# A change to a kernel

A Trainium2 kernel in raw Bass for eight cores. Each change is traced through the code before it is run; then its result is given, and at the end why.

## The inputs

From the reference program:

~~~python
D_MODEL = 2048
BATCH = 2
SEQ = 4096
DEPTH = 1
HEAD_DIM = 128
HEADS_PER_GROUP = 8
DILATED_GROUPS = ((128, 1), (512, 4), (2048, 16))
N_ATTN_GROUPS = len(DILATED_GROUPS)
ATTN_QKV = N_ATTN_GROUPS * HEADS_PER_GROUP * HEAD_DIM
ATTN_OUT = HEADS_PER_GROUP * HEAD_DIM
BLK = 128
ROPE_THETA = 500000.0
ROT_DIM = HEAD_DIM // 4
POOL_SIZES = (2, 4, 8, 16)
POOL_WIDTH = D_MODEL // 2
POOL_GROUP = POOL_WIDTH // len(POOL_SIZES)
IN_COLS = 3 * ATTN_QKV + ATTN_OUT + 2 * POOL_WIDTH + 2 * D_MODEL
NORM_EPS = 1e-6
kernel_name = "hybrid_dilated_attn_pool_gated_merge"
def setup_inputs(seed: int = 0) -> dict:
    key = jax.random.key(seed)
    ks = jax.random.split(key, 12)
    f = jnp.float32
    x = jax.random.normal(ks[0], (BATCH, SEQ, D_MODEL), f)
    norm_gain = 1.0 + 0.02 * jax.random.normal(ks[1], (D_MODEL,), f)
    w_in = jax.random.normal(ks[2], (D_MODEL, IN_COLS), f) * D_MODEL ** -0.5
    b_gates = 0.02 * jax.random.normal(ks[3], (2 * D_MODEL,), f)
    q_norm_gain = 1.0 + 0.02 * jax.random.normal(ks[4], (HEAD_DIM,), f)
    k_norm_gain = 1.0 + 0.02 * jax.random.normal(ks[5], (HEAD_DIM,), f)
    pool_maps = jax.random.normal(ks[6], (len(POOL_SIZES), POOL_GROUP, POOL_GROUP), f) * POOL_GROUP ** -0.5
    pool_scale = 1.0 + 0.1 * jax.random.normal(ks[7], (POOL_WIDTH,), f)
    w_branch_attn = jax.random.normal(ks[8], (ATTN_OUT, D_MODEL), f) * ATTN_OUT ** -0.5
    w_branch_pool = jax.random.normal(ks[9], (POOL_WIDTH, D_MODEL), f) * POOL_WIDTH ** -0.5
    w_out = jax.random.normal(ks[10], (D_MODEL, D_MODEL), f) * D_MODEL ** -0.5
    return {"x": x, "norm_gain": norm_gain, "w_in": w_in, "b_gates": b_gates,
            "q_norm_gain": q_norm_gain, "k_norm_gain": k_norm_gain,
            "pool_maps": pool_maps, "pool_scale": pool_scale,
            "w_branch_attn": w_branch_attn, "w_branch_pool": w_branch_pool, "w_out": w_out}
~~~

## The kernel

This version passes the check below. Parts that the changes do not touch are left out, as marked.

~~~python
import numpy as np
import concourse.bass as bass
import concourse.mybir as mybir
from concourse.bass_utils import run_bass_kernel_spmd
from contextlib import ExitStack
F32 = mybir.dt.float32
BF16 = mybir.dt.bfloat16
AF = mybir.ActivationFunctionType
ALU = mybir.AluOpType
D = 2048
KC = 16
TOWN = 1024
THALO = 2048
NTOK = TOWN + THALO
SEQ = 4096
EPS = 1e-6
NHEAD = 8
SQ128 = float(np.sqrt(128.0))
PRE = 16
UW = PRE + TOWN
CQ, CK, CV, CZA, CU, CZP, CG = 0, 3072, 6144, 9216, 10240, 11264, 12288
C_QG, C_KG, C_PS, C_BG, C_IC = 0, 1, 2, 10, 42
NCST = 42 + 64
M_A, M_B, M_C = 0, 512, 1024
NMSK = 1536
T_G = (0, 1152, 2688)
NTAB = 1152 + 1536 + 3072
SEQ_G = ((1, 2, 0), (2, 1, 0), (1, 2, 0), (2, 1, 0))
UNITS = [(g, 2 * hp + i, n == 0, n == 2) for hp in range(4) for n, g in enumerate(SEQ_G[hp]) for i in range(2)]
TILES = [("o", i) for i in range(9)] + [("h", i) for i in (14, 13, 12)] + [("h", i) for i in range(12)]
U_PARTS = ((0, 347), (347, 347), (694, 346))
NV = (9, 12, 24)
def qk_parts(g, kind):
    own = [("o", 0, 512), ("o", 512, 512)]
    if kind == "q":
        return own
    return {0: [("h", 1920, 128)], 1: [("h", 1536, 512)], 2: [("h", 512 * m, 512) for m in range(4)]}[g] + own
def rope_cuts(g, kind):
    if kind == "q":
        return [(0, 1024)]
    return {0: [(0, 640), (640, 1152)], 1: [(0, 768), (768, 1536)], 2: [(0, 1024), (1024, 2048), (2048, 3072)]}[g]
GATES = {1: 0, 2: 2, 3: 3}
START = [
# ... lines 44 to 55 left out
SMALL = {
# ... lines 57 to 71 left out
def cut_needs(g, kind, c):
    if kind == "q":
        return 1
    return {0: (1, 2), 1: (2, 2), 2: (3, 3, 5)}[g][c]
def order():
    steps = []
    def project(key, between=None):
        for part in range(4):
            steps.append(("mm", key, part))
            steps.extend((between or {}).get(part + 1, ()))
    def front(j):
        return [("sq", j), ("sc", j)]
    def spelled(s):
        if s[0] == "t":
            return [("turn",) + s[1:], ("ev",) + s[1:]]
        return front(s[1]) if s[0] == "f" else [("map",) + s[1:]]
# ... lines 88 to 105 left out
        for blk in (2 * gq, 2 * gq + 1):
# ... lines 107 to 128 left out
    at = {}
    def put(i, quarter, *what):
        at.setdefault((i, quarter), []).extend(what)
# ... lines 132 to 135 left out
    for i, key in enumerate(row):
        put(i, 4, ("end", key))
        if key[0] == "qk":
            u, kind, c = key[1:]
            short = row[i + 1][0] == "qk" and UNITS[row[i + 1][1]][0] == 0 and row[i + 1][2:] == ("k", 0)
            put(i + 1, 4 if short else 2, ("nrm", key))
            g = UNITS[u][0]
            cuts = [n for n in range(len(rope_cuts(g, kind))) if cut_needs(g, kind, n) == c]
            for n in cuts:
                rope = (u, kind, n)
                if g == 2 and kind == "k":
                    put(i + (1, 1, 1)[n], (2, 2, 4)[n], ("rope0",) + rope)
                    put(i + (3, 3, 3)[n], (1, 4, 1)[n], ("rope1",) + rope)
                elif kind == "k":
                    put(i + 1, 4 if short else 2, ("rope0",) + rope)
                    put(i + (2, 3)[n], (4, 1)[n], ("rope1",) + rope)
                else:
                    put(i + 1, 3, ("rope0",) + rope)
                    put(i + 2, 3, ("rope1",) + rope)
# ... lines 155 to 168 left out
    for i, key in enumerate(row):
# ... lines 170 to 184 left out
    def load(src, row, *keys, slot=None):
        if slot is None:
            slot, ctr[0] = ctr[0] % 4, ctr[0] + 1
        loads.append((src, row, slot, keys[-1]))
        for k in keys:
            of.setdefault(k, len(loads) - 1)
    for blk in range(2):
# ... lines 192 to 195 left out
        for blk in (2 * gq, 2 * gq + 1):
# ... lines 197 to 211 left out
    def gate(db):
        for w in range(2):
            load("in", CG + w * D + 128 * db, ("g", db, w, 0), ("g", db, w, 1))
# ... lines 215 to 222 left out
    return loads, of
ZE = ((0, PRE, 512 - PRE), (1, PRE, 512), (0, 512, 512), (0, TOWN, PRE), (1, PRE + 512, 512))
RING = {"pp": 3, "psc": 2, "pnd": 2, "rr": 2, "sq": 2, "E": 3, "pt": 2, "rot": 2}
def taken(step):
    what = step[0]
    if what == "mm" and step[2] == 0:
        return [("psc" if step[1][0] == "ze" and step[1][1] > 2 else "pp", step[1])]
    if what == "end" and step[1][0] in ("zp", "za"):
        return [("rr", step[1])]
    if what == "end" and step[1][0] == "qk":
        return [("sq", step[1])]
    if what == "nrm":
        return [("rr", step[1])]
    if what == "map":
        return [("psc", step)] + ([("pt", step)] if step[2] == 0 else [])
    if what == "y":
        return [("pnd" if step[3] else "psc", step)]
    ring = {"gain": ("pp",), "turn": ("pnd",), "zfin": ("rr",), "s": ("psc", "E"), "p": ("pnd",), "rope0": ("rot",)}
    return [(r, step) for r in ring.get(what, ())]
def emptied(ring, key):
    what = key[0]
# ... lines 244 to 255 left out
        return {"zfin": ("v_zs", ("ze",) + key[1:]), "zp": ("v_pt", ("map",) + key[1:]), "qk": ("v_ks", key),
                "za": ("v_aT", key)}[what]
    if ring == "sq":
        return "ps", key
    if ring == "E":
        return "pv", ("p",) + key[1:]
    if ring == "pt":
        return "d_pt", key[:2]
    return "v_rope", ("rope1",) + key[1:]
def ring_slots(steps):
    slot, before, held = {}, {}, {r: [] for r in RING}
    for step in steps:
        for ring, key in taken(step):
            n = len(held[ring])
            held[ring].append(key)
            slot[ring, key] = n % RING[ring]
            before[ring, key] = held[ring][n - RING[ring]] if n >= RING[ring] else None
    return slot, before
class Counts:
    def __init__(self, known):
        self.known, self.noted, self.total = known, {}, {}
    def up(self, name, key, by):
        self.total[name] = self.total.get(name, 0) + by
        self.noted[name, key] = self.total[name]
        return by
    def on(self, name, key):
        return self.known[name, key] if self.known else 1
SIGNALS = (["pp", "tp", "ps", "sc", "pv", "y", "o"]
# ... lines 284 to 290 left out
def build_program(known=None):
    nc = bass.Bass("TRN2", target_bir_lowering=False)
    xh = nc.dram_tensor("xh", [NTOK, D], F32, kind="ExternalInput").ap()
    w_in = nc.dram_tensor("w_in", [128 * 128, KC * 128], F32, kind="ExternalInput").ap()
    w_y = nc.dram_tensor("w_y", [16 * 128, 16 * 128], F32, kind="ExternalInput").ap()
    w_out = nc.dram_tensor("w_out", [4 * 128, KC * 512], F32, kind="ExternalInput").ap()
    pmaps = nc.dram_tensor("pmaps", [128, 8 * 256], F32, kind="ExternalInput").ap()
    gain = nc.dram_tensor("gain", [1, D], F32, kind="ExternalInput").ap()
    cst_d = nc.dram_tensor("cst", [128, NCST], F32, kind="ExternalInput").ap()
    msk_d = nc.dram_tensor("msk", [128, NMSK], F32, kind="ExternalInput").ap()
    tab_d = nc.dram_tensor("tab", [64, NTAB], F32, kind="ExternalInput").ap()
    out_d = nc.dram_tensor("out", [TOWN, D], F32, kind="ExternalOutput").ap()
    pt_d = nc.dram_tensor("pt_spill", [128, 8 * TOWN], BF16, kind="Internal").ap()
    steps = order()
    loads, load_of = weight_loads()
    slot, before = ring_slots(steps)
    C = Counts(known)
    with ExitStack() as es:
# ... lines 309 to 311 left out
        def place(name, shape, dt, at=None):
            nbytes = int(np.prod(shape[1:])) * (4 if dt == F32 else 2)
            if at is None:
                at = top[0]
                top[0] += ((nbytes + 31) // 32) * 32
            assert at + nbytes <= limit, (name, at, nbytes, limit)
            return nc.alloc_sbuf_tensor_at("s_" + name, shape, dt, offset=at)
        class Zone:
            def __init__(self, at, size):
                self.at, self.end = at, at + size
            def put(self, name, shape, dt):
                t = place(name, shape, dt, at=self.at)
                self.at += ((int(np.prod(shape[1:])) * (4 if dt == F32 else 2) + 31) // 32) * 32
                assert self.at <= self.end, (name, self.at, self.end)
                return t
# ... lines 327 to 330 left out
        aT_at = top[0]
# ... lines 332 to 338 left out
        cst = place("cst", [128, NCST], F32)
        ones = place("ones", [128, 128], BF16)
        halfb = place("halfb", [128, 32], F32)
        sq_t = [place(f"sq{i}", [128, 512], BF16) for i in range(2)]
        rr_t = [place(f"rr{i}", [128, 512], F32) for i in range(2)]
        R_at = top[0]
        R_size = limit - R_at
# ... lines 346 to 362 left out
        zB = Zone(R_at, R_size)
# ... lines 364 to 367 left out
        E_t = [zB.put(f"E{i}", [128, 512], BF16) for i in range(3)]
        ND_t = [zB.put(f"ND{i}", [128, 2, TOWN], F32) for i in range(2)]
        zB.at = max(zB.at, R_at + 5 * 4 * D)
        vS1 = zB.put("vSb", [128, 12, 256], BF16)
        kS[0] = zB.put("kS0", [128, 3072], BF16)
        qS[0] = zB.put("qS0", [128, 1024], BF16)
        rot_t[1] = zB.put("rot1", [64, 1024], BF16)
        rot_t[0] = zB.put("rot0", [64, 1024], BF16)
        vS_t = [vS1, vS2]
        zC = Zone(R_at, R_size)
        mT = zC.put("mT", [128, KC, TOWN], BF16)
        wo = [zC.put("wo0", [128, KC, 512], BF16), None, None, None]
# ... lines 380 to 391 left out
        def psb(name):
            return es.enter_context(nc.psum_tensor("p_" + name, [128, 512], F32))
        pp_t = [psb(f"pp{i}") for i in range(3)]
        pS = psb("pS")
        psc_t = [psb(f"psc{i}") for i in range(2)]
        pnd_t = [psb(f"pnd{i}") for i in range(2)]
        tp_t = [p[:, :].bitcast(BF16) for p in pnd_t]
        bank = {"pp": pp_t, "psc": psc_t, "pnd": pnd_t}
        sem = {k: es.enter_context(nc.semaphore("s_" + k)) for k in SIGNALS}
        def on(name, key):
            return sem[name], C.on(name, key)
        def up(name, key, by=1):
            return sem[name], C.up(name, key, by)
        def free(ring, key):
            held = before[ring, key]
            return None if held is None else on(*emptied(ring, held))
        def held_in(key):
            ring = "psc" if key[0] == "ze" and key[1] > 2 else "pp"
            return bank[ring][slot[ring, key]]
        def columns(key):
            what = key[0]
            if what == "u":
                blk, p = key[1:]
                lo, n = U_PARTS[p] if blk > 1 else (128 * p - 128, 144 if p == 8 else 128)
                return "o", lo, n
            if what == "ze":
                return ("o",) + ZE[key[1]][1:]
            if what == "qk":
                side, lo, n = qk_parts(UNITS[key[1]][0], key[2])[key[3]]
                return side, lo + (PRE if side == "o" else 0), n
            return "o", PRE + 512 * key[-1], 512
# ... lines 423 to 436 left out
        def stored(u, kind, i):
            g = UNITS[u][0]
            t = kS[u % 2] if kind == "k" else qS[u % 2]
            side, lo, n = qk_parts(g, kind)[i]
            if g == 0:
                c0 = (lo - 1920 if side == "h" else 128 + lo) if kind == "k" else lo
                return t[:, c0:c0 + n], 1
            if g == 1:
                t4 = t[:, 0:1536 if kind == "k" else 1024].rearrange("p (r l) -> p r l", r=4)
                c0 = 128 * i
                return t4[:, :, c0:c0 + 128], 4
            if side == "h":
                return t[:, 0:2048].rearrange("p (r l) -> p r l", r=16)[:, :, lo // 16:lo // 16 + 32], 16
            own = t[:, 2048:3072] if kind == "k" else t[:, 0:1024]
            return own.rearrange("p (r l) -> p r l", r=8)[:, :, lo // 8:lo // 8 + 64], 8
        def spread(ap2, q):
            return ap2 if q == 1 else ap2.rearrange("p (l r) -> p r l", r=q)
        MASK = {"A": mskb[:, M_A:M_A + 512], "B": mskb[:, M_B:M_B + 512], "C": mskb[:, M_C:M_C + 512]}
        def batch(u, b):
            g, h = UNITS[u][0], UNITS[u][1]
            ks, qs = kS[u % 2], qS[u % 2]
            vs = vS_t[u // 2 % 2][:, :, 128 * (h % 2):128 * (h % 2) + 128]
            sc, pv = [], []
            if g == 0:
                for qq in range(2):
                    i, e0 = 2 * b + qq, qq * 256
                    q_ap = qs[:, 128 * i:128 * i + 128]
                    sc.append((ks[:, 128 * i:128 * i + 128], q_ap, e0, 128))
                    sc.append((ks[:, 128 * i + 128:128 * i + 256], q_ap, e0 + 128, 128))
                    pv.append((qq * 128, [(vs[:, i, :], e0, 0, 128), (vs[:, i + 1, :], e0 + 128, 0, 128)]))
                return sc, MASK["A" if b == 0 else "B"], pv
            if g == 1:
                ks3 = ks[:, 0:1536].rearrange("p (r l) -> p r l", r=4)
                qs3 = qs[:, 0:1024].rearrange("p (r l) -> p r l", r=4)
                for qq in range(2):
                    e0 = qq * 256
                    q_ap = qs3[:, b, 128 * qq:128 * qq + 128]
                    sc.append((ks3[:, b, 128 * qq:128 * qq + 128], q_ap, e0, 128))
                    sc.append((ks3[:, b, 128 * qq + 128:128 * qq + 256], q_ap, e0 + 128, 128))
                    pv.append((qq * 128, [(vs[:, 3 * b + qq, :], e0, 0, 128), (vs[:, 3 * b + qq + 1, :], e0 + 128, 0, 128)]))
                return sc, MASK["A"], pv
            ksh = ks[:, 0:2048].rearrange("p (r l) -> p r l", r=16)
            kso = ks[:, 2048:3072].rearrange("p (r l) -> p r l", r=8)
            qs3 = qs[:, 0:1024].rearrange("p (r l j) -> p r j l", r=8, j=2)
            for pq in range(2):
                pi, e0 = b + 4 * pq, pq * 256
                sc.append((ksh[:, pi, :], qs3[:, pi, 0, :], e0, 64))
                sc.append((ksh[:, pi + 8, :], qs3[:, pi, 1, :], e0 + 64, 64))
                sc.append((kso[:, pi, :], qs3[:, pi, :, :], e0 + 128, 128))
                pv.append((64 * pq, [(vs[:, 16 + pi, :], e0 + 128, None, 128), (vs[:, pi, :], e0, 0, 64),
                                     (vs[:, pi + 8, :], e0 + 64, 128, 64)]))
            return sc, MASK["C"], pv
        def sums(u, b, bank_ap):
            g, NDs = UNITS[u][0], ND_t[UNITS[u][1] % 2]
            if g == 0:
                return NDs[:, :, 256 * b:256 * b + 256], bank_ap.rearrange("p (w c) -> p w c", w=2)
            if g == 1:
                return (NDs[:].rearrange("p w (l r) -> p w r l", r=4)[:, :, b, :],
                        bank_ap.rearrange("p (w c) -> p w c", w=2))
            return (NDs[:].rearrange("p w (l s b) -> p w s b l", s=4, b=4)[:, :, :, b, :],
                    bank_ap.rearrange("p (w s l) -> p w s l", w=2, s=4))
        def rows_of(u, kind):
            return kS[u % 2] if kind == "k" else qS[u % 2]
        def rope_table(u, kind, c, row):
            g = UNITS[u][0]
            c0, c1 = rope_cuts(g, kind)[c]
            if g == 1 and kind == "q":
                return tab[row:row + 32, T_G[1]:T_G[2]].rearrange("p (r l) -> p r l", r=4)[:, :, 128:384]
            t0 = T_G[g] + c0 + (0 if kind == "k" else {0: 128, 2: 2048}[g])
            return tab[row:row + 32, t0:t0 + c1 - c0]
        def x_buffer(j):
            return j % 4 if j < 9 else (j - 8) % 3
        def pe_program(t):
            v_of = {}
            def quarter(key, part):
                what = key[0]
                ring = "psc" if what == "ze" and key[1] > 2 else "pp"
                P = held_in(key)
                _, _, ws, _ = loads[load_of[key]]
                if part == 0:
                    if free(ring, key):
                        t.wait_ge(*free(ring, key))
                    t.wait_ge(*on(f"d_w{ws}", load_of[key]))
                    if what == "v":
                        t.wait_ge(*on(f"d_w{ws + 1}", load_of[key] + 1))
                if what == "v":
# ... lines 523 to 525 left out
                    if part == 0 and pair == 0 and n == 0:
                        t.wait_ge(*on("a_tp", ("turn", 11, 0)))
                        t.wait_ge(*on("v_tp", ("turn", 11, 1)))
                        t.wait_ge(*on("a_h16", 0))
                    if part == 0 and pair == 0 and n == 1:
                        t.wait_ge(*on("a_tp", ("turn", 23, 0)))
                        t.wait_ge(*on("v_tp", ("turn", 23, 1)))
                    c = part // 2
                    if 2 * pair + c >= len(v_of[n]):
# ... lines 535 to 556 left out
            for step in steps:
# ... lines 558 to 581 left out
                elif what == "map":
# ... lines 583 to 590 left out
                    P = psc_t[slot["psc", step]]
                    for k2 in range(2):
                        ins = t.matmul(P[:], lhsT=pm[:, 2 * gq + k2, 128 * half:128 * half + 128],
                                       rhs=dT[:, 2 * gq + k2, 512 * m:512 * m + 512], start=k2 == 0, stop=k2 == 1)
                    ins.then_inc(*up("sc", step))
                elif what == "nrm":
                    key = step[1]
                    n = columns(key)[2]
                    t.wait_ge(*on("a_sq", key))
                    if nrm_before[key]:
                        t.wait_ge(*on("a_rr", ("ln", nrm_before[key])))
                    t.matmul(pS[:, 0:n], lhsT=ones[:], rhs=sq_t[slot["sq", key]][:, 0:n], start=True,
                             stop=True).then_inc(*up("ps", key))
                elif what == "s":
                    u, b = step[1:]
                    if free("psc", step):
                        t.wait_ge(*free("psc", step))
                    if b == 0:
                        t.wait_ge(*on("v_rope", ("rope1", u, "q", 0)))
                    P = psc_t[slot["psc", step]]
                    for k_ap, q_ap, e0, n in batch(u, b)[0]:
                        ins = t.matmul(P[:, e0:e0 + n], lhsT=k_ap, rhs=q_ap, start=True, stop=True)
                    ins.then_inc(*up("sc", step))
                elif what == "p":
                    u, b = step[1:]
                    t.wait_ge(*free("pnd", step))
                    t.wait_ge(*on("v_E", (u, b)))
                    if b == 0 and u % 2 == 0:
                        t.wait_ge(*on("a_v", ("v", u // 2, (NV[UNITS[u][0]] - 1) // 2)))
                    P = pnd_t[slot["pnd", step]]
                    E = E_t[slot["E", ("s", u, b)]]
                    for c0, jobs in batch(u, b)[2]:
                        for of_ones in range(2):
                            for ji, (v_ap, e0, oc, n) in enumerate(jobs):
                                if oc is None:
# ... lines 626 to 630 left out
                                ins = t.matmul(o_ap, lhsT=ones[:] if of_ones else v_ap, rhs=E[:, e0:e0 + n],
                                               start=ji == 0, stop=ji == len(jobs) - 1)
                    ins.then_inc(*up("pv", step))
                elif what == "y":
                    db, m, br = step[1:]
# ... lines 636 to 648 left out
                elif what == "o":
# ... lines 650 to 658 left out
                    P = (pp_t + [pS])[n % 4]
                    for db in range(KC):
                        if n == 0 and db == KC - 1:
                            t.wait_ge(*on("v_mT", KC - 1))
                        ins = t.matmul(P[:], lhsT=mT[:, db, 128 * tt:128 * tt + 128], rhs=wo[cg][:, db, :],
                                       start=db == 0, stop=db == KC - 1)
                    ins.then_inc(*up("o", n))
        normed = [s[1] for s in steps if s[0] == "nrm"]
        nrm_before = {k: (normed[i - 1] if i else None) for i, k in enumerate(normed)}
        def act_program(a):
            def silu(key, P, n, ready):
                R = rr_t[slot["rr", key]][:, 0:n]
                if free("rr", key):
                    a.wait_ge(*free("rr", key))
                a.wait_ge(*ready)
                a.activation(out=R, in_=P, func=AF.Exp, scale=-1.0).then_inc(*up("a_si", (key, 0)))
                a.wait_ge(*on("a_si", (key, 0)))
                a.activation(out=R, in_=R, func=AF.Ln, bias=1.0).then_inc(*up("a_si", (key, 1)))
                a.wait_ge(*on("a_si", (key, 1)))
                a.activation(out=R, in_=R, func=AF.Exp, scale=-1.0).then_inc(*up("a_si", (key, 2)))
            a.dma_start(out=grow[:], in_=gain).then_inc(*up("d_gr", 0, 16))
            a.wait_ge(*on("v_one", "ones"))
            a.activation(out=halfb[:, 0:1], in_=ones[:, 0:1], func=AF.Square).then_inc(*up("a_hb", 0))
            for step in steps:
# ... lines 683 to 729 left out
                elif what == "end" and step[1][0] == "v":
                    key = step[1]
                    n, pair = key[1:]
                    k = min(2, NV[UNITS[2 * n][0]] - 2 * pair)
                    a.wait_ge(*on("pp", key))
                    if n == 0 and pair == 0:
                        a.wait_ge(*on("v_dT", 7))
                    if n > 1 and pair == 0:
                        a.wait_ge(*on("pv", ("p", 2 * n - 3, 3)))
                    a.copy(out=vS_t[n % 2][:, 2 * pair:2 * pair + k, :],
                           in_=held_in(key)[:, 0:256 * k].rearrange("p (t c) -> p t c", c=256)).then_inc(*up("a_v", key))
                elif what == "end" and step[1][0] == "qk":
                    key = step[1]
                    n = columns(key)[2]
                    a.wait_ge(*on("pp", key))
                    if free("sq", key):
                        a.wait_ge(*free("sq", key))
                    a.activation(out=sq_t[slot["sq", key]][:, 0:n], in_=held_in(key)[:, 0:n],
                                 func=AF.Square).then_inc(*up("a_sq", key))
                elif what == "nrm":
                    key = step[1]
                    n = columns(key)[2]
                    R = rr_t[slot["rr", key]][:, 0:n]
                    a.wait_ge(*free("rr", key))
                    a.wait_ge(*on("ps", key))
                    a.activation(out=R, in_=pS[:, 0:n], func=AF.Ln,
                                 bias=float(128 * EPS)).then_inc(*up("a_rr", ("ln", key)))
                    a.wait_ge(*on("a_rr", ("ln", key)))
                    a.activation(out=R, in_=R, func=AF.Exp, scale=-0.5).then_inc(*up("a_rr", key))
                elif what == "s":
                    u, b = step[1:]
                    if u == 0 and b == 0:
                        a.wait_ge(*on("tp", ("turn", 23, 1)))
                    if free("E", step):
                        a.wait_ge(*free("E", step))
                    a.wait_ge(*on("sc", step))
                    a.activation(out=E_t[slot["E", step]][:], in_=psc_t[slot["psc", step]][:], func=AF.Exp,
                                 scale=SQ128).then_inc(*up("a_E", step))
                elif what == "p" and UNITS[step[1]][2]:
                    u, b = step[1:]
                    h = UNITS[u][1]
                    if b == 0 and h > 1:
                        a.wait_ge(*on("v_aT", ("za", h - 2, 1)))
                    a.wait_ge(*on("pv", step))
                    o_ap, i_ap = sums(u, b, pnd_t[slot["pnd", step]][:])
                    a.copy(out=o_ap, in_=i_ap).then_inc(*up("a_nd", step))
                elif what == "inv":
                    h = step[1]
                    den = ND_t[h % 2][:, 1, :]
                    a.wait_ge(*on("v_nd", ("p", last_unit[h], 3)))
                    a.activation(out=den, in_=den, func=AF.Ln).then_inc(*up("a_in", (h, 0)))
                    a.wait_ge(*on("a_in", (h, 0)))
                    a.activation(out=den, in_=den, func=AF.Exp, scale=-1.0).then_inc(*up("a_in", (h, 1)))
# ... lines 783 to 804 left out
        def dve_program(v):
# ... lines 806 to 828 left out
            def spread_gain(q):
                step = ("gain", q)
                v.wait_ge(*on("pp", step))
                v.tensor_copy(out=gb[:, 512 * q:512 * q + 512],
                              in_=pp_t[slot["pp", step]][:]).then_inc(*up("v_gb", step))
# ... lines 834 to 836 left out
            for step in steps:
# ... lines 838 to 878 left out
                elif what == "end" and step[1][0] in ("zp", "za"):
                    key = step[1]
                    R = rr_t[slot["rr", key]]
                    v.wait_ge(*on("a_si", (key, 2)))
                    v.tensor_tensor(out=R[:], in0=held_in(key)[:], in1=R[:], op=ALU.mult).then_inc(*up("v_z", key))
                elif what == "map":
# ... lines 885 to 889 left out
                    v.wait_ge(*(on("v_zs", ("ze", 4)) if eb < 2 else on("v_z", ("zp", eb, m))))
                    v.wait_ge(*on("sc", step))
                    v.scalar_tensor_tensor(out=pt_t[slot["pt", ("map", eb, 0)]][:, ms],
                                           in0=psc_t[slot["psc", step]][:],
                                           scalar=cst[:, C_PS + eb:C_PS + eb + 1], in1=s_ap, op0=ALU.mult,
                                           op1=ALU.mult).then_inc(*up("v_pt", step))
                elif what == "nrm":
                    key = step[1]
                    u, kind, i = key[1:]
                    n = columns(key)[2]
                    o_ap, q = stored(u, kind, i)
                    gcol = C_KG if kind == "k" else C_QG
                    if u == 0 and kind == "q" and i == 0:
                        v.wait_ge(*on("d_pt0", ("map", 6)))
                        v.wait_ge(*on("d_pt1", ("map", 7)))
                    if u == 1 and kind == "k" and i == 0:
                        v.wait_ge(*on("tp", ("turn", 23, 1)))
                    if u > 1 and kind == "k" and i == 0:
                        v.wait_ge(*on("sc", ("s", u - 2, 3)))
                    v.wait_ge(*on("a_rr", key))
                    v.scalar_tensor_tensor(out=o_ap, in0=spread(held_in(key)[:, 0:n], q), scalar=cst[:, gcol:gcol + 1],
                                           in1=spread(rr_t[slot["rr", key]][:, 0:n], q), op0=ALU.mult,
                                           op1=ALU.mult).then_inc(*up("v_ks", key))
                elif what == "rope1":
                    u, kind, c = step[1:]
# ... lines 915 to 918 left out
                    def shaped(x):
                        return x.rearrange("p (r l) -> p r l", r=4) if g == 1 and kind == "q" else x
# ... lines 921 to 927 left out
                    v.tensor_tensor(out=shaped(R[0:32, 0:n]), in0=shaped(R[32:64, 0:n]), in1=rope_table(u, kind, c, 32),
                                    op=ALU.mult).then_inc(*up("v_rope", (step, 0)))
                    v.tensor_tensor(out=o_ap, in0=o_ap, in1=rope_table(u, kind, c, 0),
                                    op=ALU.mult).then_inc(*up("v_rope", (step, 1)))
                    v.wait_ge(*on("v_rope", (step, 1)))
                    v.tensor_tensor(out=o_ap, in0=o_ap, in1=shaped(R[0:32, 0:n]),
                                    op=ALU.add).then_inc(*up("v_rope", step))
                elif what == "s":
                    u, b = step[1:]
                    E = E_t[slot["E", step]]
                    if u == 0 and b == 0:
                        v.wait_ge(*on("d_msk", 0))
                    v.wait_ge(*on("a_E", step))
                    v.tensor_tensor(out=E[:], in0=E[:], in1=batch(u, b)[1], op=ALU.mult).then_inc(*up("v_E", (u, b)))
                elif what == "p" and not UNITS[step[1]][2]:
                    u, b = step[1:]
                    if b == 0:
                        p = unit_before[u]
                        v.wait_ge(*on("a_nd" if UNITS[p][2] else "v_nd", ("p", p, 3)))
                    v.wait_ge(*on("pv", step))
                    o_ap, i_ap = sums(u, b, pnd_t[slot["pnd", step]][:])
                    v.tensor_tensor(out=o_ap, in0=i_ap, in1=o_ap, op=ALU.add).then_inc(*up("v_nd", step))
                elif what == "inv":
                    h = step[1]
                    v.wait_ge(*on("a_in", (h, 1)))
                    v.tensor_tensor(out=ND_t[h % 2][:, 0, :], in0=ND_t[h % 2][:, 0, :], in1=ND_t[h % 2][:, 1, :],
                                    op=ALU.mult).then_inc(*up("v_in", h))
                elif what == "zm":
                    h, m = step[1:]
                    key = ("za", h, m)
                    ms = slice(512 * m, 512 * m + 512)
                    v.wait_ge(*on("v_in", h))
                    v.wait_ge(*on("v_z", key))
                    v.tensor_tensor(out=aT[:, h, ms], in0=ND_t[h % 2][:, 0, ms], in1=rr_t[slot["rr", key]][:],
                                    op=ALU.mult).then_inc(*up("v_aT", key))
                    if h == 5 and m == 1:
                        v.wait_ge(*on("a_hb", 0))
# ... lines 965 to 987 left out
        def free_pt(step):
            held = before["pt", step]
            return on(f"d_pt{slot['pt', step]}", ("map", held[1]))
        def pool_program(g):
            def weights(i):
                src, row, ws, _ = loads[i]
                rows = (w_in if src == "in" else w_y)[row:row + 128, :].rearrange("p (k c) -> p k c", k=KC)
                earlier = [k for k in range(i) if loads[k][2] == ws]
                if earlier:
                    last = loads[earlier[-1]][3]
                    g.wait_ge(*on("y" if last[0] == "y" else "pp", last))
                g.dma_start(out=wx[:] if ws == 4 else wr[:, ws], in_=rows).then_inc(*up(f"d_w{ws}", i, 16))
            def output_weights(cg, piece):
                g.dma_start(out=wo[cg][:, 4 * piece:4 * piece + 4, :],
                            in_=w_out[cg * 128:(cg + 1) * 128, piece * 2048:(piece + 1) * 2048].rearrange(
                                "p (k c) -> p k c", k=4)).then_inc(*up(f"d_wo{cg}", piece, 16))
# ... lines 1004 to 1039 left out
            def tokens(j):
                side, ti = TILES[j]
                i = x_buffer(j)
                if j == 8:
                    s.dma_start(out=xt_t[i][0:16, :], in_=xh[NTOK - 16:NTOK, :]).then_inc(*up(f"d_x{i}", j, 16))
                    s.dma_start(out=xt_t[i][16:128, :], in_=xh[THALO - 128:THALO - 16, :]).then_inc(*up("d_x8", 0, 16))
                    return
                row = ti * 128 if side == "h" else THALO - PRE + ti * 128
                s.dma_start(out=xt_t[i][:], in_=xh[row:row + 128, :]).then_inc(*up(f"d_x{i}", j, 16))
# ... lines 1049 to 1092 left out
            def _(t):
                pe_program(t)
            @block.scalar
            def _(a):
                act_program(a)
            @block.vector
            def _(v):
                dve_program(v)
            @block.gpsimd
            def _(g):
                pool_program(g)
            @block.sync
            def _(s):
                sp_program(s)
# ... lines 1107 to 1150 left out
_NC_CACHE = {}
# ... lines 1152 to 1166 left out
    for core in range(8):
# ... lines 1168 to 1174 left out
        cst = np.zeros((128, NCST), np.float32)
# ... lines 1176 to 1184 left out
    for core in range(8):
# ... lines 1186 to 1189 left out
~~~

## The check

Each version is built for the chip and then run in the instruction-level simulator with its race detector on. The run must end, and the outputs must be finite and agree with the reference within bounds. A version can fail by a data race, a semaphore race, a deadlock, NaN or inf, wrong values, a read of memory that it has not written, or a refusal by the build. The simulator fills memory that was never written with NaN and refuses most reads of bytes that still belong to an earlier tile. The race detector takes semaphore waits and drains, with what follows from them, as order. Queue order serves between TensorE's matmuls and transposes, except in the row-tile case below; on another engine it does not order a compute instruction's write after an earlier compute instruction's read, whatever the distance. It also counts as data races, when nothing orders them, two engines on one PSUM bank and 32-partition quadrant, reads included; two matmuls from different row tiles of one tiling mode into one bank and quadrant; and two Pool instructions in which different Q7 cores both read or both write the same 16 partitions, the cores being counted from each operand's start partition. A wait on an engine's compute instruction covers its earlier compute instructions. Most reads of SBUF or PSUM bytes last written under another tensor's name are refused, padding included.

## Change 1, to the kernel above

~~~diff
--- before.py
+++ after.py
@@ -73,6 +73,14 @@
     if kind == "q":
         return 1
     return {0: (1, 2), 1: (2, 2), 2: (3, 3, 5)}[g][c]
+def key_blocks(g, c):
+    if g == 0:
+        return [(0, 0, 1)] if c == 0 else [(4 * c - 3 + m, 128 * m, 1) for m in range(4)]
+    if g == 1:
+        return [(3 * r + c, r, 4) for r in range(4)]
+    return [(r, r, 16) for r in range(16)] if c == 3 else [(16 + r, r, 8) for r in range(8)]
+def last_kn(g):
+    return 5 if g == 2 else 2
 def order():
     steps = []
     def project(key, between=None):
@@ -138,17 +146,20 @@
         if key[0] == "qk":
             u, kind, c = key[1:]
             short = row[i + 1][0] == "qk" and UNITS[row[i + 1][1]][0] == 0 and row[i + 1][2:] == ("k", 0)
-            put(i + 1, 4 if short else 2, ("nrm", key))
             g = UNITS[u][0]
+            if kind == "q":
+                put(i + 1, 4 if short else 2, ("nrm", key))
+            elif g < 2 or c in (3, 5):
+                put(i + 1, 2, ("kn", u, c))
             cuts = [n for n in range(len(rope_cuts(g, kind))) if cut_needs(g, kind, n) == c]
             for n in cuts:
                 rope = (u, kind, n)
                 if g == 2 and kind == "k":
-                    put(i + (1, 1, 1)[n], (2, 2, 4)[n], ("rope0",) + rope)
-                    put(i + (3, 3, 3)[n], (1, 4, 1)[n], ("rope1",) + rope)
+                    put(i + 1, 1, ("rope0",) + rope)
+                    put(i + 2, (1, 4, 1)[n], ("rope1",) + rope)
                 elif kind == "k":
-                    put(i + 1, 4 if short else 2, ("rope0",) + rope)
-                    put(i + (2, 3)[n], (4, 1)[n], ("rope1",) + rope)
+                    put(i + 1, 1, ("rope0",) + rope)
+                    put(i + 2, (1, 4)[n] if g else 1, ("rope1",) + rope)
                 else:
                     put(i + 1, 3, ("rope0",) + rope)
                     put(i + 2, 3, ("rope1",) + rope)
@@ -223,6 +234,8 @@
     return loads, of
 ZE = ((0, PRE, 512 - PRE), (1, PRE, 512), (0, 512, 512), (0, TOWN, PRE), (1, PRE + 512, 512))
 RING = {"pp": 3, "psc": 2, "pnd": 2, "rr": 2, "sq": 2, "E": 3, "pt": 2, "rot": 2}
+def far_keys(key):
+    return key[0] == "qk" and UNITS[key[1]][0] == 2 and key[2] == "k" and key[3] < 4
 def taken(step):
     what = step[0]
     if what == "mm" and step[2] == 0:
@@ -230,7 +243,7 @@
     if what == "end" and step[1][0] in ("zp", "za"):
         return [("rr", step[1])]
     if what == "end" and step[1][0] == "qk":
-        return [("sq", step[1])]
+        return [] if far_keys(step[1]) else [("sq", step[1])]
     if what == "nrm":
         return [("rr", step[1])]
     if what == "map":
@@ -256,7 +269,9 @@
         return {"zfin": ("v_zs", ("ze",) + key[1:]), "zp": ("v_pt", ("map",) + key[1:]), "qk": ("v_ks", key),
                 "za": ("v_aT", key)}[what]
     if ring == "sq":
-        return "ps", key
+        if key[2] == "q":
+            return "ps", key
+        return "ps", ("kn", key[1], 5 if UNITS[key[1]][0] == 2 else key[3])
     if ring == "E":
         return "pv", ("p",) + key[1:]
     if ring == "pt":
@@ -339,7 +354,9 @@
         cst = place("cst", [128, NCST], F32)
         ones = place("ones", [128, 128], BF16)
         halfb = place("halfb", [128, 32], F32)
-        sq_t = [place(f"sq{i}", [128, 512], BF16) for i in range(2)]
+        sq = place("sq", [128, 1024], BF16)
+        sq_t = [sq[:, 512 * i:512 * i + 512] for i in range(2)]
+        sqh = place("sqh", [128, THALO], BF16, at=aT_at + 6 * TOWN * 2)
         rr_t = [place(f"rr{i}", [128, 512], F32) for i in range(2)]
         R_at = top[0]
         R_size = limit - R_at
@@ -373,6 +390,7 @@
         qS[0] = zB.put("qS0", [128, 1024], BF16)
         rot_t[1] = zB.put("rot1", [64, 1024], BF16)
         rot_t[0] = zB.put("rot0", [64, 1024], BF16)
+        kn_t = [zB.put(f"kn{i}", [128, 24], F32) for i in range(2)]
         vS_t = [vS1, vS2]
         zC = Zone(R_at, R_size)
         mT = zC.put("mT", [128, KC, TOWN], BF16)
@@ -464,7 +482,7 @@
                     sc.append((ks[:, 128 * i:128 * i + 128], q_ap, e0, 128))
                     sc.append((ks[:, 128 * i + 128:128 * i + 256], q_ap, e0 + 128, 128))
                     pv.append((qq * 128, [(vs[:, i, :], e0, 0, 128), (vs[:, i + 1, :], e0 + 128, 0, 128)]))
-                return sc, MASK["A" if b == 0 else "B"], pv
+                return sc, [(0, 128, 2 * b), (128, 256, 2 * b + 1), (384, 128, 2 * b + 2)], MASK["A" if b == 0 else "B"], pv
             if g == 1:
                 ks3 = ks[:, 0:1536].rearrange("p (r l) -> p r l", r=4)
                 qs3 = qs[:, 0:1024].rearrange("p (r l) -> p r l", r=4)
@@ -474,18 +492,20 @@
                     sc.append((ks3[:, b, 128 * qq:128 * qq + 128], q_ap, e0, 128))
                     sc.append((ks3[:, b, 128 * qq + 128:128 * qq + 256], q_ap, e0 + 128, 128))
                     pv.append((qq * 128, [(vs[:, 3 * b + qq, :], e0, 0, 128), (vs[:, 3 * b + qq + 1, :], e0 + 128, 0, 128)]))
-                return sc, MASK["A"], pv
+                return sc, [(0, 128, 3 * b), (128, 256, 3 * b + 1), (384, 128, 3 * b + 2)], MASK["A"], pv
             ksh = ks[:, 0:2048].rearrange("p (r l) -> p r l", r=16)
             kso = ks[:, 2048:3072].rearrange("p (r l) -> p r l", r=8)
             qs3 = qs[:, 0:1024].rearrange("p (r l j) -> p r j l", r=8, j=2)
+            blocks = []
             for pq in range(2):
                 pi, e0 = b + 4 * pq, pq * 256
+                blocks += [(e0, 64, pi), (e0 + 64, 64, pi + 8), (e0 + 128, 128, 16 + pi)]
                 sc.append((ksh[:, pi, :], qs3[:, pi, 0, :], e0, 64))
                 sc.append((ksh[:, pi + 8, :], qs3[:, pi, 1, :], e0 + 64, 64))
                 sc.append((kso[:, pi, :], qs3[:, pi, :, :], e0 + 128, 128))
                 pv.append((64 * pq, [(vs[:, 16 + pi, :], e0 + 128, None, 128), (vs[:, pi, :], e0, 0, 64),
                                      (vs[:, pi + 8, :], e0 + 64, 128, 64)]))
-            return sc, MASK["C"], pv
+            return sc, blocks, MASK["C"], pv
         def sums(u, b, bank_ap):
             g, NDs = UNITS[u][0], ND_t[UNITS[u][1] % 2]
             if g == 0:
@@ -516,6 +536,9 @@
                 if part == 0:
                     if free(ring, key):
                         t.wait_ge(*free(ring, key))
+                        held = before[ring, key]
+                        if held[0] == "qk" and held[2] == "k":
+                            t.wait_ge(*on("a_sq", held))
                     t.wait_ge(*on(f"d_w{ws}", load_of[key]))
                     if what == "v":
                         t.wait_ge(*on(f"d_w{ws + 1}", load_of[key] + 1))
@@ -597,10 +620,22 @@
                     key = step[1]
                     n = columns(key)[2]
                     t.wait_ge(*on("a_sq", key))
-                    if nrm_before[key]:
-                        t.wait_ge(*on("a_rr", ("ln", nrm_before[key])))
+                    t.wait_ge(*sums_read(step))
                     t.matmul(pS[:, 0:n], lhsT=ones[:], rhs=sq_t[slot["sq", key]][:, 0:n], start=True,
                              stop=True).then_inc(*up("ps", key))
+                elif what == "kn":
+                    u, c = step[1:]
+                    g = UNITS[u][0]
+                    t.wait_ge(*on("a_sq", ("qk", u, "k", c)))
+                    if c == (3 if g == 2 else 0):
+                        t.wait_ge(*sums_read(step))
+                    squares = {2: sqh if c == 3 else sq}.get(g)
+                    if g < 2:
+                        squares = sq_t[slot["sq", ("qk", u, "k", c)]]
+                    for n, c0, dist in key_blocks(g, c):
+                        ins = t.matmul(pS[:, n:n + 1], lhsT=squares[:, c0:c0 + 127 * dist + 1:dist], rhs=ones[:, 0:1],
+                                       start=True, stop=True)
+                    ins.then_inc(*up("ps", step))
                 elif what == "s":
                     u, b = step[1:]
                     if free("psc", step):
@@ -619,7 +654,7 @@
                         t.wait_ge(*on("a_v", ("v", u // 2, (NV[UNITS[u][0]] - 1) // 2)))
                     P = pnd_t[slot["pnd", step]]
                     E = E_t[slot["E", ("s", u, b)]]
-                    for c0, jobs in batch(u, b)[2]:
+                    for c0, jobs in batch(u, b)[3]:
                         for of_ones in range(2):
                             for ji, (v_ap, e0, oc, n) in enumerate(jobs):
                                 if oc is None:
@@ -663,8 +698,13 @@
                         ins = t.matmul(P[:], lhsT=mT[:, db, 128 * tt:128 * tt + 128], rhs=wo[cg][:, db, :],
                                        start=db == 0, stop=db == KC - 1)
                     ins.then_inc(*up("o", n))
-        normed = [s[1] for s in steps if s[0] == "nrm"]
-        nrm_before = {k: (normed[i - 1] if i else None) for i, k in enumerate(normed)}
+        sum_steps = [s for s in steps if s[0] == "nrm" or (s[0] == "kn" and s[2] == last_kn(UNITS[s[1]][0]))]
+        first_sums = on("v_one", "ones")
+        def sums_read(step):
+            if step[0] == "kn":
+                step = ("kn", step[1], last_kn(UNITS[step[1]][0]))
+            i = sum_steps.index(step)
+            return on("a_rr", ("ln", sum_steps[i - 1])) if i else first_sums
         def act_program(a):
             def silu(key, P, n, ready):
                 R = rr_t[slot["rr", key]][:, 0:n]
@@ -742,9 +782,22 @@
                     key = step[1]
                     n = columns(key)[2]
                     a.wait_ge(*on("pp", key))
-                    if free("sq", key):
-                        a.wait_ge(*free("sq", key))
-                    a.activation(out=sq_t[slot["sq", key]][:, 0:n], in_=held_in(key)[:, 0:n],
+                    if far_keys(key):
+                        u, i = key[1], key[3]
+                        if i == 0:
+                            far = [v for v in range(u) if UNITS[v][0] == 2]
+                            if far:
+                                a.wait_ge(*on("ps", ("kn", far[-1], 3)))
+                            else:
+                                a.wait_ge(*on("sc", ("map", 7, 1)))
+                                a.wait_ge(*on("v_pt", ("map", 7, 1)))
+                        o_ap = sqh[:, 512 * i:512 * i + 512]
+                    else:
+                        if free("sq", key):
+                            a.wait_ge(*free("sq", key))
+                        o_ap = sq_t[slot["sq", key]][:, 0:n]
+                        assert not (UNITS[key[1]][0] == 2 and key[2] == "k") or slot["sq", key] == key[3] - 4
+                    a.activation(out=o_ap, in_=held_in(key)[:, 0:n],
                                  func=AF.Square).then_inc(*up("a_sq", key))
                 elif what == "nrm":
                     key = step[1]
@@ -753,8 +806,8 @@
                     a.wait_ge(*free("rr", key))
                     a.wait_ge(*on("ps", key))
                     a.activation(out=R, in_=pS[:, 0:n], func=AF.Ln,
-                                 bias=float(128 * EPS)).then_inc(*up("a_rr", ("ln", key)))
-                    a.wait_ge(*on("a_rr", ("ln", key)))
+                                 bias=float(128 * EPS)).then_inc(*up("a_rr", ("ln", step)))
+                    a.wait_ge(*on("a_rr", ("ln", step)))
                     a.activation(out=R, in_=R, func=AF.Exp, scale=-0.5).then_inc(*up("a_rr", key))
                 elif what == "s":
                     u, b = step[1:]
@@ -763,8 +816,25 @@
                     if free("E", step):
                         a.wait_ge(*free("E", step))
                     a.wait_ge(*on("sc", step))
-                    a.activation(out=E_t[slot["E", step]][:], in_=psc_t[slot["psc", step]][:], func=AF.Exp,
-                                 scale=SQ128).then_inc(*up("a_E", step))
+                    if b == 0:
+                        a.wait_ge(*on("a_rr", ("kn", u)))
+                    for e0, n, blk in batch(u, b)[1]:
+                        ins = a.activation(out=E_t[slot["E", step]][:, e0:e0 + n], in_=psc_t[slot["psc", step]][:, e0:e0 + n],
+                                           func=AF.Exp, scale=kn_t[u % 2][:, blk:blk + 1])
+                    ins.then_inc(*up("a_E", step))
+                elif what == "kn" and step[2] == last_kn(UNITS[step[1]][0]):
+                    u = step[1]
+                    n = (9, 12, 24)[UNITS[u][0]]
+                    K = kn_t[u % 2][:, 0:n]
+                    if u == 0:
+                        a.wait_ge(*on("tp", ("turn", 23, 1)))
+                    if u > 1:
+                        a.wait_ge(*on("a_E", ("s", u - 2, 3)))
+                    a.wait_ge(*on("ps", step))
+                    a.activation(out=K, in_=pS[:, 0:n], func=AF.Ln, bias=float(128 * EPS)).then_inc(*up("a_rr", ("ln", step)))
+                    a.wait_ge(*on("a_rr", ("ln", step)))
+                    a.activation(out=K, in_=K, func=AF.Exp, scale=-0.5,
+                                 bias=float(np.log(SQ128))).then_inc(*up("a_rr", ("kn", u)))
                 elif what == "p" and UNITS[step[1]][2]:
                     u, b = step[1:]
                     h = UNITS[u][1]
@@ -893,21 +963,28 @@
                                            in0=psc_t[slot["psc", step]][:],
                                            scalar=cst[:, C_PS + eb:C_PS + eb + 1], in1=s_ap, op0=ALU.mult,
                                            op1=ALU.mult).then_inc(*up("v_pt", step))
+                elif what == "end" and step[1][0] == "qk" and step[1][2] == "k":
+                    key = step[1]
+                    u, _, i = key[1:]
+                    n = columns(key)[2]
+                    o_ap, q = stored(u, "k", i)
+                    if u == 1 and i == 0:
+                        v.wait_ge(*on("tp", ("turn", 23, 1)))
+                    if u > 1 and i == 0:
+                        v.wait_ge(*on("sc", ("s", u - 2, 3)))
+                    v.wait_ge(*on("pp", key))
+                    v.tensor_scalar_mul(out=o_ap, in0=spread(held_in(key)[:, 0:n], q),
+                                        scalar1=cst[:, C_KG:C_KG + 1]).then_inc(*up("v_ks", key))
                 elif what == "nrm":
                     key = step[1]
                     u, kind, i = key[1:]
                     n = columns(key)[2]
                     o_ap, q = stored(u, kind, i)
-                    gcol = C_KG if kind == "k" else C_QG
-                    if u == 0 and kind == "q" and i == 0:
+                    if u == 0 and i == 0:
                         v.wait_ge(*on("d_pt0", ("map", 6)))
                         v.wait_ge(*on("d_pt1", ("map", 7)))
-                    if u == 1 and kind == "k" and i == 0:
-                        v.wait_ge(*on("tp", ("turn", 23, 1)))
-                    if u > 1 and kind == "k" and i == 0:
-                        v.wait_ge(*on("sc", ("s", u - 2, 3)))
                     v.wait_ge(*on("a_rr", key))
-                    v.scalar_tensor_tensor(out=o_ap, in0=spread(held_in(key)[:, 0:n], q), scalar=cst[:, gcol:gcol + 1],
+                    v.scalar_tensor_tensor(out=o_ap, in0=spread(held_in(key)[:, 0:n], q), scalar=cst[:, C_QG:C_QG + 1],
                                            in1=spread(rr_t[slot["rr", key]][:, 0:n], q), op0=ALU.mult,
                                            op1=ALU.mult).then_inc(*up("v_ks", key))
                 elif what == "rope1":
@@ -938,7 +1015,7 @@
                     if u == 0 and b == 0:
                         v.wait_ge(*on("d_msk", 0))
                     v.wait_ge(*on("a_E", step))
-                    v.tensor_tensor(out=E[:], in0=E[:], in1=batch(u, b)[1], op=ALU.mult).then_inc(*up("v_E", (u, b)))
+                    v.tensor_tensor(out=E[:], in0=E[:], in1=batch(u, b)[2], op=ALU.mult).then_inc(*up("v_E", (u, b)))
                 elif what == "p" and not UNITS[step[1]][2]:
                     u, b = step[1:]
                     if b == 0:
@@ -957,6 +1034,8 @@
                     key = ("za", h, m)
                     ms = slice(512 * m, 512 * m + 512)
                     v.wait_ge(*on("v_in", h))
+                    if h == 6 and m == 0:
+                        v.wait_ge(*on("ps", ("kn", 19, 3)))
                     v.wait_ge(*on("v_z", key))
                     v.tensor_tensor(out=aT[:, h, ms], in0=ND_t[h % 2][:, 0, ms], in1=rr_t[slot["rr", key]][:],
                                     op=ALU.mult).then_inc(*up("v_aT", key))
~~~

### Trace

1. Diff, hunk by hunk.
 - `key_blocks`, `last_kn`: new maps from a K part to (pS column, first column, stride), and the part closing a unit's sums.
 - `order()`: K parts lose `nrm` and gain `("kn", u, c)` in quarter 2; the K `rope0`/`rope1` steps move.
 - `far_keys`, `taken`, `emptied`: group-2 halo K parts leave the `sq` ring; K parts in the ring are emptied by `ps` of a `kn`.
 - Placement: `sq` becomes one [128,1024] tensor with two views; `sqh` lies over aT heads 6 and 7; `kn_t` (2 x 96 bytes) is appended to zB.
 - `batch`: returns an extra list (column, width, block), moving mask and pv to indices 2 and 3.
 - `quarter`: an extra `a_sq` wait when the bank held a K part.
 - PE: `nrm` waits through `sums_read`; `kn` does one-column matmuls into pS.
 - ACT: `end` of qk picks `sqh` or `sq`; the `ln` key becomes the step; `s` does several Exp with `scale=kn_t`; `kn` does Ln and Exp.
 - DVE: a new `end` branch for K does `tensor_scalar_mul` from the pp bank; `nrm` is left for q; `s` uses index 2; `zm` gets a wait for `sqh`.

2. Does the block map agree between `key_blocks` and `batch`? For g=0, c=0 gives block 0, c=1 gives 1..4 and c=2 gives 5..8, nine in all. Batch b=0 uses 0, 1 (256 wide, from 128 to 384), 2; b=3 uses 6, 7, 8. For g=1, `3*r + c` runs 0..11 and batch b uses 3b..3b+2. For g=2, halo blocks 0..15 have stride 16 and end column 15+2032 = 2047, inside THALO; own blocks 16..23 have stride 8 and end at 7+1016 = 1023, inside `sq`. Batch b=3, pq=1 has pi=7 and uses 7, 15, 23. The indices agree.

3. Is the scale algebra right? K now holds gain times the raw projection. `bias=float(np.log(SQ128))` with `scale=-0.5` yields SQ128/sqrt(sum + 128*EPS), which is the former K normalisation times the former Exp scale. The scores put keys on partitions, since `lhsT=k_ap`, so a [128,1] scale per key is the right shape. Rope is linear and commutes with a per-key factor. This closes on the formula.

4. Can the `sq` views hold parts 4 and 5 side by side? UNITS begins with two g=1 units (3 K + 2 q parts each, so 10 entries), then two g=2 units (2 + 2 each). A g=2 unit starts at an even count if each unit's K parts precede its q parts and units run in order, giving slots 0 and 1 as the assert `slot["sq", key] == key[3] - 4` demands. The exact `row` is partly left out; no printed line contradicts it.

5. Does `sqh` collide with its overlay? It takes 2048 x 2 = 4096 bytes at offset 6 x 2048 of aT, exactly heads 6 and 7. The first group-2 unit is 2; its i=0 Square waits on `sc` and `v_pt` of `("map", 7, 1)`. Later ones wait on `("kn", far[-1], 3)`. The last group-2 unit is 19 (hp=3 opens with units 18 and 19), and `zm` for h=6, m=0 waits on `("ps", ("kn", 19, 3))`, so aT heads 6 and 7 are written after the last read. The other users of the overlay sit in left-out lines.

6. Does writing pS column by column damage earlier columns? Each is a lone `start=True, stop=True` matmul. The Trainium skill's PSUM page states that such a start clears the written bits of the bank, not its data, and nothing accumulates, so columns 0..n-1 survive until Ln reads them. The first matmul waits through `sums_read` for the previous `ln`; for unit 0 it waits on `v_one`. The final Ln waits on `ps` of the last `kn`, which covers the earlier ones. Closed.

7. Is `kn_t` reuse ordered? Unit u writes `kn_t[u % 2]` after `a_E` of `("s", u-2, 3)`; readers at b=0 wait on `a_rr` of `("kn", u)`. Its zone bytes are first touched at unit 0 after `tp` of turn 23. The operand is fp32 [128,1] in SBUF, legal as a ScalarE scale.

8. Now the pp bank. Formerly ACT squared the bank and DVE read it only at `nrm`, behind `a_rr`, which followed `ps`, which followed `a_sq`. That chain kept the two readers apart. What orders them for K now?
 ACT at `end`: `a.wait_ge(*on("pp", key))`, then Square with `in_=held_in(key)[:, 0:n]`, incrementing `a_sq`.
 DVE at the same `end`: `v.wait_ge(*on("pp", key))`, then `tensor_scalar_mul` with `in0=spread(held_in(key)[:, 0:n], q)`, incrementing `v_ks`.
 Both start from the same `pp` increment and read the same 2 KiB bank on all 128 partitions.

9. Does another wait order them in some trip? First trip, u=0, i=0: DVE has no wait beyond `pp`, since the `tp` line needs u == 1 and the `sc` line needs u > 1. ACT has at most the `sq` slot wait, which looks at an earlier key. Middle trip, u=2, i=0: DVE waits on `sc` of unit 0's last scores and ACT on the maps; neither waits for this key's `a_sq` or `v_ks`. At i=1..3 of unit 2 ACT waits on `pp` alone and DVE on `pp` alone. Last K part, u=23, i=2: DVE again has `pp` only, and ACT has `pp` and a ring wait on an earlier `ps`.

10. Does the added wait in `quarter` help? `t.wait_ge(*on("a_sq", held))` holds the next matmul into that bank until ACT has read; it orders PE after both readers, not the readers against each other. The Trainium skill's PSUM page says two engines on one bank and quadrant collide, ScalarE read with VectorE read included, and that the chip raises an error instead of arbitrating. The check counts reads too. Every K part thus has an unordered pair of accesses.

11. Remaining places. Three Exp activations into one E tile cover 0..512 without overlap, and only the last increments `a_E`, which covers the earlier ones. Rot order for g=1: both `rope0` at i+1, `rope1` at i+2 quarters 1 and 4, and the q `rope0` comes later, so no cycle shows. `v_ks` is still raised by DVE alone, in program order. zB grows by 192 bytes; its limit cannot be formed from the printed lines, but growth is small.

12. Weighing. Nothing printed stops the build, and the index maps and overlay waits close. The unordered ACT Square and DVE multiply on one pp bank are present for every K part, starting with unit 0's first, and do not depend on schedule. The forecast is a data race reported as a PSUM bank conflict between ScalarE and VectorE.

Verdict before the run: it fails with a data race (chance of passing: 4 in 100).

### Result

The version failed with a data race.

~~~text
PsumBankConflict: PSUM bank conflict (core 0): DVE READ(p_pp2) and the earlier Activation READ(p_pp2) both use PSUM bank 2, partitions 0-31, and nothing orders them: the earlier instruction is Activation instruction #182 and engine DVE is only synchronized with Activation instructions through #179.
Prior Instruction I-12670 : ACT Activation out=[dt.bfloat16@s_sq_54_set:[[1024, 128], [1, 512]]] in=[dt.float32@p_pp2_set:[[512, 128], [1, 512]], 0, 1, 0] func=ActivationFunctionType.Square  update:S[s_a_sq]++1
Current Instruction I-14980 : DVE TensorScalarPtr out=[dt.bfloat16@s_kS0_88_set:[[3072, 128], [384, 4], [1, 128]]] in=[dt.float32@p_pp2_set:[[512, 128], [1, 4], [4, 128]], dt.float32@s_cst_51_set+1:[[106, 128], [1, 1]]] op0=AluOpType.mult reverse0=False op1=AluOpType.bypass reverse1=False apply_transpose=False is_tensor_scalar_addr=False is_scalar_tensor_tensor=False is_tensor_tensor_scan=False negate_second_output=False  update:S[s_v_ks]++1
~~~

## Trying a fix

Steps 8 to 10 found this fault. Activation #182 is the Square reading `p_pp2` into `s_sq_54`; I-14980 is the DVE multiply into `s_kS0_88`, with DVE synchronised only through Activation #179. A repair can put the DVE read after that key's `a_sq`, which itself follows `pp`.

~~~diff
--- before.py
+++ after.py
@@ -973,5 +973,5 @@
                     if u > 1 and i == 0:
                         v.wait_ge(*on("sc", ("s", u - 2, 3)))
-                    v.wait_ge(*on("pp", key))
+                    v.wait_ge(*on("a_sq", key))
                     v.tensor_scalar_mul(out=o_ap, in0=spread(held_in(key)[:, 0:n], q),
                                         scalar1=cst[:, C_KG:C_KG + 1]).then_inc(*up("v_ks", key))
~~~

Every K multiply now follows the Square of its own key, which had waited for `pp`, so both readers and the matmul are ordered in each trip. The semaphore and counts already exist and space is unchanged. The new wait could close a cycle only if ACT waits, directly or through another engine, for a later DVE step; the printed waits point to earlier ones. The larger risk is a fault this one hid, in the left-out users of the `kn_t` or `sqh` bytes, or in the moved rope steps. Chance of passing: 73 in 100.

The patched version passed the check.

The run confirms that putting the K multiply behind its key's `a_sq` clears the report and that nothing it hid fails the check; the patched version was not run on a chip. The patch cures the fault; each K multiply now also waits for whatever its key's Square waits for. The `a_sq` wait in `quarter` is likely redundant now, if the left-out `pp` case of `emptied` names `v_ks`. The forecast's doubts about `kn_t` and `sqh` guessed at left-out lines.

## Why change 1 failed

The rule comes from the message and the Trainium skill's PSUM page: two engines on one bank and quadrant conflict, ScalarE read against VectorE read included. Change 1 moved the DVE read of a K part to `end`, where it waits for `pp`, as the Square does. A shared wait on the producing matmul puts neither reader first.

In the earlier kernel the DVE read stood at `nrm`, behind `a_rr`, which followed `ps`, which followed `a_sq`.

On trn2 the page measures error 1004 and mostly wrong data for such reads, so results on a chip would be at risk whenever the two reads overlap; the version was not run there.

The trace in hindsight. The forecast was right, and by the true cause: steps 8, 9 and 10 decide it, and they hold.

Step 11 is false in "Three Exp activations into one E tile": a group-2 batch has six blocks, widths 64, 64, 128 twice, which still cover 512 columns; groups 0 and 1 have three. Step 1 is too wide in "K parts lose `nrm` and gain `("kn", u, c)`": by `elif g < 2 or c in (3, 5)`, a group-2 unit gains a `kn` only at parts 3 and 5.

Step 4 rested on the left-out part of `row`, step 5 on left-out overlay users, and step 10's "after both readers" on the left-out `pp` case of `emptied`. The patched version keeps the slot assert, the `sqh` overlay, the moved rope steps and the 192 added bytes, so those doubts are settled for the check.

To carry over. When a change moves a PSUM read, list the waits that stood at the old place and check that the waits left, with what follows from them, still order it against every other engine's access to that bank and quadrant, reads included; a shared wait on the producing matmul does not.
